# A change to a kernel

A Trainium2 kernel in raw Bass. Each change is traced through the code before it is run; then its result is given, and at the end why.

## The inputs

From the reference program:

~~~python
D_MODEL = 1024
BATCH = 1
SEQ = 512
DEPTH = 2
HEAD_DIM = 64
ATTN_HEADS = 8
ATTN_KV_HEADS = 2
ATTN_GROUP = ATTN_HEADS // ATTN_KV_HEADS
WINDOW = 128
ATTN_BLOCK = 128
ROPE_THETA = 10000.0
RET_HEADS = 4
RET_DK = 64
RET_DV = 64
RET_CHUNK = 128
GLA_HEADS = 4
GLA_DK = 32
GLA_DV = 64
GLA_CHUNK = 64
GLA_GATE_RANK = 16
GLA_GATE_NORMALIZER = 16.0
EPS = 1e-6
ATTN_W = ATTN_HEADS * HEAD_DIM
RET_W = RET_HEADS * RET_DV
GLA_W = GLA_HEADS * GLA_DV
D_MIX = ATTN_W + RET_W + GLA_W
IN_SIZES = (
    ATTN_HEADS * HEAD_DIM, ATTN_KV_HEADS * HEAD_DIM, ATTN_KV_HEADS * HEAD_DIM, ATTN_W,
    RET_HEADS * RET_DK, RET_HEADS * RET_DK, RET_HEADS * RET_DV, RET_W,
    GLA_HEADS * GLA_DK, GLA_HEADS * GLA_DK, GLA_HEADS * GLA_DV, GLA_W,
    GLA_GATE_RANK,
)
D_IN = sum(IN_SIZES)
IN_SPLITS = [int(s) for s in np.cumsum(IN_SIZES)[:-1]]
Q_BLOCK = 128
LN_EPS = 1e-5
RMS_EPS = 1e-5
N_BUCKETS = 32
MAX_DISTANCE = 2048
N_BIAS_COLS = 16
A_HEADS = 4
A_QK = 64
A_V = 128
D_V = 64
def setup_inputs(seed=0):
    out = dict(first_inputs(seed))
    for name, value in second_inputs(seed + 1).items():
        if name != "x":
            out[name + "_2"] = value
    return out
def setup_inputs(seed=0):
    import zlib
    import numpy as np
    out = dict(_drawn_inputs(seed))
    spreads = {}
    factors = {'pre_norm_gain': 3.238,
     'post_norm_gain': 5.763,
     'attn_sinks': 8.0,
     'gla_gate_b': 8.0,
     'gla_norm_gain': 7.901,
     'ev_lambda_2': 3.077,
     'ev_subln_2': 8.0,
     'od_cmp_pe_2': 7.821,
     'od_q_norm_2': 8.0,
     'od_kv_norm_2': 8.0,
     'ffn_conv_b_2': 8.0}
    for name, (base, spread) in spreads.items():
        noise = np.random.default_rng([zlib.crc32(name.encode()), seed]).standard_normal(out[name].shape)
        drawn = base * np.exp(spread * noise) if base else spread * noise
        out[name] = jnp.asarray(drawn.astype(out[name].dtype))
    for name, factor in factors.items():
        out[name] = (out[name] * factor).astype(out[name].dtype)
    return out
~~~

## The kernel

This version passes the check below. Parts that the changes do not touch are left out, as marked.

~~~python
from contextlib import ExitStack
import numpy as np
import concourse.bass as bass
from concourse import mybir
F32 = mybir.dt.float32
F32R = mybir.dt.float32r
I32 = mybir.dt.int32
ACT = mybir.ActivationFunctionType
ALU = mybir.AluOpType
AX = mybir.AxisListType
P = 128
T = 512
B = 128
NB = T // B
D = 1024
KD = D // P
NEG = -1e30
HUGE = 3e38
# ... lines 19 to 24 left out
SLOTS = 4
TILE = T * 4
HSPAN = 896
# ... lines 28 to 30 left out
NTILES = 34
LN_EXP = "natural_log_exp_and_others"
def t5_bucket(dist):
    n = np.maximum(dist, 0)
# ... lines 35 to 43 stand in the diff
    out = {}
    eye = np.eye(P)
    rot = np.zeros((1, P, P))
    for n, half in enumerate((16,)):
        for m in range(P):
            if m % (2 * half) < half:
# ... lines 50 to 67 left out
    q, c = np.arange(P)[:, None], np.arange(2 * B)[None]
    rel = q + B - c
    out["window"] = np.where((rel >= 0) & (rel < 128), 0, NEG)
    out["causal"] = np.where(q + np.arange(T)[None] - 127 >= 0, 0, NEG)
    j, i = np.arange(P)[:, None], np.arange(P)[None]
# ... lines 73 to 80 stand in the diff
    out["onehot"] = np.concatenate(hot, 1)
    return {k: np.ascontiguousarray(v, dtype=f) for k, v in out.items()}
class Side:
    def __init__(self):
        self.given, self.taken, self.last = {}, {}, None
        self.job = self.seg = self.turn = self.group = self.sq = self.step = 0
        self.emptied = {"act": 0, "dve": 0}
        self.first = self.depth = self.base = 0
    def signals(self, sem, n=1):
        self.given[id(sem)] = self.given.get(id(sem), 0) + n
        self.last = (sem, self.given[id(sem)])
        return sem
    def after(self, sem, n=1):
        self.taken[id(sem)] = self.taken.get(id(sem), 0) + n
# ... lines 95 to 99 left out
        self.first, self.depth, self.base = self.job, depth, base
    def bank(self):
        return self.base + (self.job - 1 - self.first) % self.depth
def build(nc, io, cst, out, stop=None):
    ctx = ExitStack()
    with ctx:
# ... lines 106 to 112 left out
        H = sb("H", [KD, T])
        Z = sb("Z", [NTILES, T])
        BIAS = sb("BIAS", [8 * HSPAN])
        RING = sb("RING", [2 * SLOTS, 8, P])
# ... lines 117 to 125 left out
        ROWS = nc.alloc_sbuf_tensor_at("ROWS", [P, NB, D], F32, offset=ends["H"])
# ... lines 127 to 131 left out
            halves.append(nc.alloc_sbuf_tensor_at(f"WTHIRD{at}", [P, 8, P], F32R, offset=ends["BIAS"] + at))
# ... lines 133 to 154 left out
        PS = ctx.enter_context(nc.psum_tensor("PS", [P, 8, T], F32))
# ... lines 156 to 159 left out
        UNIT_MAX = [TINY[:, c:c + 8] for c in (56, 152, 104)]
# ... lines 161 to 177 left out
        DECAY = BIAS[:, 0:2048].rearrange("p (h i) -> p h i", h=4)
        UPPER = BIAS[:, 2048:2560]
        WINDOW = BIAS[:, 2560:2816]
        SUBM = BIAS[:, 2816:3072].rearrange("p (a i) -> p a i", a=2)
        HEADS, HEADS_32 = BIAS[:, 3072:3076], BIAS[:, 3072:3104]
        BREF = BIAS[:, 3104:3168]
# ... lines 184 to 192 stand in the diff
        LAMP = SMALL[:, 600:856]
        CAUSAL = SMALL[:, 0:512]
        KCB = Z[:, 30, 0:124]
        VC = SMALL[0:31, 576:704].rearrange("p (g d) -> p g d", g=2)
# ... lines 197 to 205 left out
        HALVES = [STAT[:, i, :] for i in range(4)]
# ... lines 207 to 211 left out
        def z(i, n=1):
            return Z[:, i, :] if n == 1 else Z[:, i:i + n, :].rearrange("p a t -> p (a t)")
        def ztok(i, tt, c0, n):
            return Z[:, i, tt * P + c0:tt * P + c0 + n]
# ... lines 216 to 235 left out
        SE = [spare(f"SE{i}", ends["S"] + 4 * UNIT_AT[i], [UNIT_AT[i + 1] - UNIT_AT[i]]) for i in range(4)]
# ... lines 237 to 257 left out
        acc_ready, acc_free_act, acc_free_dve = sem("acc_ready"), sem("acc_free_act"), sem("acc_free_dve")
        at_scores, at_scaled, at_exp, at_probs, at_turned, at_turn_free, at_values, at_mixed = (
            sem(f"at_{n}") for n in ("scores", "scaled", "exp", "probs", "turned", "turn_free", "values", "mixed"))
# ... lines 261 to 265 left out
        swa_scores, swa_scaled, swa_exp, swa_recip, swa_probs, swa_turned, swa_turn_free, swa_values, swa_mixed = (
            sem(f"swa_{n}") for n in ("scores", "scaled", "exp", "recip", "probs", "turned", "turn_free", "values", "mixed"))
        ret_scores, ret_masked, ret_values, ret_mixed = (sem(f"ret_{n}") for n in ("scores", "masked", "values", "mixed"))
        gla_far, gla_far_free, gla_own, gla_near, gla_weighed, gla_values, gla_mixed, gla_sums = (
            sem(f"gla_{n}") for n in ("far", "far_free", "own", "near", "weighed", "values", "mixed", "sums"))
# ... lines 271 to 277 left out
        def cols(w, c0, n, k0=0, nk=KD):
# ... lines 279 to 281 left out
        def job(kind, chunks, src, dst, how="copy", by="act", m=P, **more):
            return dict(kind=kind, chunks=chunks, src=src, dst=dst, how=how, by=by, m=m, **more)
        def feat(w, c0, src, dst, m=P, nk=KD, **more):
            chunks = [[cols(w, c0, m, k0, min(8, nk - k0))] for k0 in range(0, nk, 8)]
# ... lines 286 to 296 stand in the diff
                got.append(j)
                got += due
                due = [j.pop("then")(j)] if "then" in j else []
            got += due
            banks = [j for j in got for _ in range(banks_of(j))]
# ... lines 302 to 358 left out
        def out_jobs(w, nk, how):
            if how == "copy":
                return [feat(w, 128 * n, src, z(n), nk=nk, n=n, scale=GB[:, n:n + 1]) for n in range(KD)]
            return [feat(w, 128 * n, mixed_src, X[:, n, :], nk=nk, how="res", by="dve", n=n) for n in range(KD)]
        QA, KA, VA, BQ, BK, BV = 0, 4, 8, 12, 18, 24
        def even_jobs():
            w = io["ev_w_in_2"][0]
# ... lines 366 to 374 stand in the diff
            return woven(jobs)
        CQT, SK, WK, SV, WV, CQ, CKV, KR, QN, QR, KN, MV, CK, CV = 0, 4, 6, 8, 9, 10, 13, 15, 16, 20, 22, 26, 30, 32
        def odd_jobs():
            w, raw = io["od_w_in_2"][0], [X[:, k, :] for k in range(KD)]
            ck, cv = (feat(w, 512 + kv * 128, src, z(d), how="shift", second=z(d + 1)) for kv, d in ((0, CK), (1, CV)))
            cqt = [feat(w, 128 * i, src, z(CQT + i)) for i in range(4)]
            sk, wk = (feat(w, 512 + br * 256, src, z(d), how="swap", second=z(d + 1)) for br, d in ((1, SK), (2, WK)))
            sv, sv_turned, wv, wv_turned = (dict(kind="V", chunks=[], of=j, by="act", how="turned", to=j["dst"]) if n else j
# ... lines 383 to 395 left out
            got = [ck, cv, cqt[0], cqt[1], windows, cqt[2], cq[0], cmp[0], cq[1], cmp[1], cq[2], cmp[2], ckv[0], cmp[3],
# ... lines 397 to 399 left out
        def cmp_jobs():
            got = []
# ... lines 402 to 436 left out
        def half(tile, h, t0, n):
            return Z[64 * (h % 2):64 * (h % 2) + 64, tile, t0:t0 + n]
        def hout(tile, h, b):
            return H[64 * (h % 2):64 * (h % 2) + 64, tile, b * B:b * B + B]
        def unit(groups, turns, values, dst, scale, joint=False, diff=False, gates=None, late=False):
            c, side, at = 0, any(g["side"] for g in groups), 0
            for g in groups:
                g["c"], c = c, c + g["n"]
            n_main = sum(not g["side"] for g in groups)
            softmaxes = []
            if joint:
                softmaxes = [(a, 0, c, a) for a in range(2)]
            else:
                for g in groups:
                    for a in range(2):
                        softmaxes.append((a, g["c"], g["n"], a if g["side"] else 2 * side + n_main * a + at))
# ... lines 453 to 460 stand in the diff
            end = x - stride * n
            cut = slice(x, end if end >= 0 else None, -stride)
            return view[:, cut] if len(view.shape) == 2 else view[:, :, cut]
        def swa_pairs():
            got = []
            for t in range(4):
                for b in range(NB):
                    k0 = max(0, b - 1)
                    n = (b + 1 - k0) * B
                    got.append(dict(t=t, b=b, n=n, q=[half(AQ + t, h, b * B, B) for h in range(2)],
                                    k=[half(AK + (t // 2 + h) % 2, h, k0 * B, n) for h in range(2)], bias=WINDOW[:, 2 * B - n:2 * B],
                                    values=[ztok(AV, kb, 64 * (t // 2), 64) for kb in range(k0, b + 1)]))
# ... lines 473 to 477 left out
        def even_units():
            got = []
            for h0 in (0, 2):
                for b in UNIT_BLOCKS:
                    n = (b + 1) * B
                    bias = back(BFULL4[:, h0:h0 + 2, :], b * B + 127, n)
                    groups = [group([[half(QA + 2 * m + h0 // 2, h, b * B, B)] for h in range(2)],
                                    [[half(KA + 2 * m + h0 // 2, h, 0, n)] for h in range(2)], n, bias) for m in range(2)]
                    turns = fours([(a, kb * B, B) for kb in range(b + 1) for a in range(2)])
                    values = [(a, ztok(VA + h0 + a, kb, 0, P)) for kb in range(b + 1) for a in range(2)]
# ... lines 488 to 506 stand in the diff
            for t in range(4):
                g = t // 2
                for b in UNIT_BLOCKS:
                    n = (b + 1) * B
                    q = [[half(CQT + t, h, b * B, B)] for h in range(2)]
                    rows = [slice(64 * a, 64 * a + 64) for a in range(2)]
                    groups = [group(Z[:, CQT + t, b * B:b * B + B], KCB[:, 62 * g:62 * g + 62], 31,
                                    back(BFULL8[:, 2 * t:2 * t + 2, :], B * b + 480, 31, 16), side=True)]
                    bias = back(BFULL8[:, 2 * t:2 * t + 2, :], B * b + 511, n)
                    groups += [group(q, [[Z[r, kt + (g + a) % 2, 0:n]] for a, r in enumerate(rows)], n, bias) for kt in (SK, WK)]
                    values = [(a, VC[:, g, :]) for a in range(2)]
                    turns = []
# ... lines 519 to 526 left out
            for t in range(4):
                for b in UNIT_BLOCKS:
# ... lines 529 to 532 left out
                    bias = back(CAUSAL, b * B + 127, n).unsqueeze(1).broadcast_to([P, 2, n])
                    turns = fours([(a, kb * B, B) for kb in range(b + 1) for a in range(2)])
                    values = [(a, ztok(MV + t, kb, 64 * a, 64)) for kb in range(b + 1) for a in range(2)]
# ... lines 536 to 613 left out
        GROUPS = [[(4, 1, 0), (2, 0, 16)], [(2, 1, 16)]]
# ... lines 615 to 619 left out
        def split_chunks():
            c, landed, n_jobs, n_used, got = 0, [0] * SLOTS, 0, 0, []
            turn, freed, held = 0, [None] * 6, 0
            for s, l in stages:
                n_jobs += BANKS.get(s, 0)
                first = len(got)
                for j in jobs_of(s, l):
                    for i, parts in enumerate(j["chunks"]):
                        landed[c % SLOTS] += 16 * len(parts)
                        if j["kind"] in "FT":
# ... lines 630 to 640 left out
                            got.append((RING[:, c % SLOTS, 0:parts[0][2] if j["kind"] == "F" else 8, :], (loaded[c % SLOTS], landed[c % SLOTS]), c,
                                        pair, freed[pair]))
                            freed[pair] = done
                        c += 1
                    n_jobs += banks_of(j)
            return got
        N_CONST = [0]
        BIAS_IN = {"even_mix": 16 * 4, "odd_in": 16 * 6, "odd_up": 16 * 6, "odd_mix": 16 * 7}
        C_IN = 16 * 3
        ROWS_IN = 16 * sum(len(g) for g in VECTORS[1:])
        block = ctx.enter_context(nc.Block())
        @block.gpsimd
        def _(pool):
            n_const = [0]
            def load(dst, src):
                n_const[0] += 1
                pool.dma_start(dst, src).then_inc(const_in, 16)
# ... lines 658 to 677 left out
        def _(sp):
# ... lines 679 to 683 left out
            for g, group in enumerate(VECTORS[1:], 1):
                for c0, m, rows in group:
                    r0 = c0 - group[0][0]
                    sp.dma_start(VROWS[r0:r0 + m, g * P:g * P + P], rows).then_inc(rows_in, 16)
            for k in (0, 2, 4, 6):
                sp.dma_start(MOD_W[k], w_mod[k * P:k * P + P, 0:2048]).then_inc(mod_loaded[k], 16)
            for s, l in stages:
                js = jobs_of(s, l)
                n_jobs += BANKS.get(s, 0)
                for n, j in enumerate(js):
                    for parts in j["chunks"]:
# ... lines 695 to 704 left out
                        for d0, m, nk, part in parts:
                            to = RING[:, c % SLOTS, 0:nk, :] if j["kind"] != "T" else \
# ... lines 707 to 724 left out
        def _(pe):
# ... lines 726 to 786 left out
            def row_features(j):
                banks, k, total = [], 0, 2 * len(j["chunks"])
                for parts in j["chunks"]:
                    pair = pairs[at_split[0]]
                    landed[at_chunk[0] % SLOTS] += 16 * len(parts)
                    at_chunk[0] += 1
                    at_split[0] += 1
                    pe.wait_ge(w_split, at_split[0])
                    whi, wlo = (w[pair][:, :, :].rearrange("p (k j) n -> p k (j n)", k=2) for w in (WHI, WLO))
# ... lines 796 to 802 stand in the diff
                            mm(banks[b], lo[:, rows], whi[:, i, :], start=False, stop=False)
                            ins = mm(banks[b], hi[:, rows], wlo[:, i, :], start=False, stop=(k == total - 1))
                            if k == total - 1:
# ... lines 806 to 809 left out
            def linear(jobs, n_inputs, meet=None, lag=LAG, at_step=None, also=None, head=2):
# ... lines 811 to 814 left out
                for j in jobs:
# ... lines 816 to 822 left out
                    if "back" in j:
                        pe.wait_ge(*freed[me.job - 1 - j["back"]])
                    if j["kind"] == "R":
                        ins = mm(bank, j["rot"], j["of"]["dst"], start=True, stop=True)
                    elif j["kind"] == "Q":
                        for i in range(j["n"]):
                            pe.wait_ge(sq_ready, n_sq + j["first"] + i + 1)
# ... lines 830 to 840 left out
                    elif j["kind"] == "F":
                        k, total = 0, sum(parts[0][2] for parts in j["chunks"])
                        for parts in j["chunks"]:
                            nk, i2 = parts[0][2], pairs[at_split[0]]
# ... lines 845 to 860 left out
                    elif j["kind"] == "G":
                        w, nk = slot(j["chunks"][0])
# ... lines 863 to 869 left out
                    elif j["kind"] == "C":
                        if j["kv"] == 0 and j["h"] == 0:
                            pe.wait_ge(cmp_ready, me.after(cmp_ready))
                        for a, parts in enumerate(j["chunks"]):
                            w, nk = slot(parts)
# ... lines 875 to 877 left out
                    elif j["kv"] == 0:
                        w, nk = slot(j["chunks"][0])
                        for i in range(2):
                            ins = mm(bank[:, 0:62], w[:, i, :], H1[:, i, :], start=(i == 0), stop=(i == 1))
                    else:
                        w, nk = slot(j["chunks"][0])
# ... lines 884 to 888 left out
            def last_rows(n_met):
# ... lines 890 to 895 left out
                def row_products(b, h, k, pair):
                    hi, lo = hidden(k)
                    bank, rows = PS[:, 2 * b + h, :], slice(b * B, b * B + B)
# ... lines 899 to 932 left out
            def attention(units):
                def scores(u, g):
                    if g["free"]:
                        pe.wait_ge(at_scaled, g["free"])
# ... lines 937 to 942 stand in the diff
                            out = PS[:, g["bank"], a * g["n"]:(a + 1) * g["n"]] if g["side"] else PS[:, g["bank"] + a, 0:g["n"]]
                            if g["side"] and a:
                                pe.wait_ge(at_scores, g["ready"] - 1)
                            ins = mm(out, g["q"][a][k], g["k"][a][k], start=(k == 0), stop=(k == last))
                            if k == last:
                                ins.then_inc(at_scores, 1)
                def turn(u, i):
# ... lines 950 to 954 left out
                    buf = SE[u["se"]]
                    for x, (a, c, w) in enumerate(u["turns"][i]):
                        c += a * u["width"]
                        ins = nc.tensor.transpose(PS[0:w, TURN_BANK[at], x * B:x * B + B], buf[:, c:c + w], IDN)
                    ins.then_inc(at_turned, 1)
                def values(u):
                    pe.wait_ge(at_turn_free, u["turned"])
                    if u["mixed_before"]:
                        pe.wait_ge(at_mixed, u["mixed_before"])
# ... lines 964 to 969 stand in the diff
                                continue
                            out = PS[:, 7, b * B:b * B + B] if u["diff"] else PS[64 * b:64 * b + 64, u["values_bank"], 0:B]
                            ins = mm(out, v, probs, start=(i < 2), stop=(i >= last))
                            if i >= last:
                                ins.then_inc(at_values, 1)
                def head_sums():
                    pe.wait_ge(at_scaled, units[-1]["groups"][-1]["count"])
# ... lines 977 to 988 left out
                for i in range(-1, n + 4):
                    turns = range(len(units[i - 3]["turns"])) if 0 <= i - 3 < n else []
                    groups = units[i + 1]["groups"] if i + 1 < n else []
# ... lines 992 to 1002 left out
            def swa_lane(l):
# ... lines 1004 to 1020 left out
                def values(i):
# ... lines 1022 to 1043 left out
            def state_lane(l):
# ... lines 1045 to 1098 left out
                def far(qb):
                    for jb in range(qb):
                        pe.wait_ge(*used[-2])
                        k0 = (0, 0, 128, 384)[qb] + jb * B
# ... lines 1103 to 1310 left out
        def _(act):
# ... lines 1312 to 1315 left out
            def take():
                me.emptied_by("act")
                act.wait_ge(acc_ready, me.job)
                return PS[:, me.bank(), :]
            def square(dst, src, k, used):
                if k >= 2:
                    act.wait_ge(*used)
                fn(dst, src, ACT.Square).then_inc(me.signals(sq_ready), 1)
            def rstd(dst, src, eps):
                fn(dst, src, ACT.Ln, bias=eps).then_inc(me.signals(act_step), 1)
                act.wait_ge(*me.last)
                fn(dst, dst, ACT.Exp, scale=-0.5).then_inc(me.signals(rstd_ready), 1)
            def shifted(tiles, bias, split=True):
                for k, t in enumerate(tiles):
                    act.wait_ge(normed, me.after(normed))
                    fn(HI[:, k, :] if split else t, t, ACT.Identity, bias=bias(k), scale=1.0).then_inc(me.signals(hi_ready), 1)
            def shifted_late(k, n, lows):
                act.wait_ge(lo_ready, lows + k + 1)
                fn(X[:, k, :], X[:, k, :], ACT.Identity, bias=LNB[:, n, k:k + 1], scale=1.0).then_inc(me.signals(x_shifted), 1)
            def inputs(tiles, added=False, first=0, to=HI):
                for k, t in enumerate(tiles, first):
# ... lines 1337 to 1352 stand in the diff
                    raw, landed, _, pair, freed = chunks[n_hi[0]]
                    act.wait_ge(*landed)
                    if freed:
                        act.wait_ge(*freed)
                    fn(WHI[pair][:, 0:raw.shape[1], :], raw, ACT.Copy).then_inc(w_hi, 1)
# ... lines 1358 to 1363 left out
            def linear(jobs, l, tail=None, late=None, hold=False, early=False, three=False, to_three=False, loads=None):
                n, upto = 0, at_split[0] + sum(len(j["chunks"]) for j in jobs if j["kind"] in "FT") if hold else len(chunks)
                weights(at_split[0] + 1)
                for i, j in enumerate(jobs):
# ... lines 1368 to 1371 left out
                    if jobs[0]["how"] == "conv" and l == 1 and 2 + KD <= i < 2 + 2 * KD:
                        x = X[:, i - 2 - KD, :]
                        act.wait_ge(*me.last)
                        fn(x, x, ACT.Copy, scale=ALPHA).then_inc(me.signals(x_scaled), 1)
# ... lines 1376 to 1397 left out
                    if j["kind"] == "T":
                        for b in range(NB):
                            bank = take()
                            fn(j["dst"][:, :, b * B:b * B + B], bank.rearrange("p (i n) -> p i n", i=NB), ACT.Copy) \
                                .then_inc(me.signals(acc_free_act), 1)
# ... lines 1403 to 1407 left out
                    how, m = j["how"], j.get("m", P)
                    if "square" in j:
                        fn(NORM_SQ[:, j["square"], :], bank, ACT.Square).then_inc(me.signals(sq_ready), 1)
                    if tail is not None:
                        square(SQS[:, j["n"] % 2, :], bank, j["n"], (sq_used, reused(tail, j["n"])))
                    if how == "copy" and "scale" in j:
                        fn(j["dst"], bank[0:m, :], ACT.Copy, scale=j["scale"]).then_inc(me.signals(acc_free_act), 1)
                    elif how == "copy":
                        fn(j["dst"], bank, ACT.Copy).then_inc(me.signals(acc_free_act), 1)
                    elif how == "halves":
                        if n_halves[0] >= 4:
                            act.wait_ge(halves_used, n_halves[0] - 3)
                        to = HALVES[n_halves[0] % 4]
                        n_halves[0] += 1
                        for q in range(4):
                            other = 32 * (q ^ 1)
                            fn(to[32 * q:32 * q + 32, :], bank[other:other + 32, :], ACT.Copy).then_inc(me.signals(act_step), 1)
                        fn(j["dst"], bank, ACT.Copy).then_inc(me.signals(acc_free_act), 1)
                    elif how == "gates":
                        act.wait_ge(gates_open, j["l"] + 1)
                        for q in range(4):
                            r = slice(32 * q, 32 * q + m)
                            fn(j["dst"][r, :], bank[r, :], ACT.Copy).then_inc(me.signals(act_step if q < 3 else acc_free_act), 1)
                    elif how == "silu":
                        fn(j["dst"], bank, ACT.Silu).then_inc(me.signals(acc_free_act), 1)
                    elif how == "shift":
                        for a, to in enumerate((j["dst"], j["second"])):
                            r = slice(64 * a, 64 * a + 64)
                            fn(to[0:64, :], bank[r, :], ACT.Copy).then_inc(me.signals(act_step), 1)
                            fn(to[64:128, 0:T - 1], bank[r, 1:T], ACT.Copy) \
                                .then_inc(me.signals(acc_free_act if a else act_step), 1)
                    elif how == "rstd":
                        a = 0 if j["first"] == 0 else 1
                        fn(NORM_RS[:, a, :], bank, ACT.Ln, bias=EPS5).then_inc(me.signals(acc_free_act), 1)
                        if a:
                            act.wait_ge(*me.last)
                            fn(NORM_RS, NORM_RS, ACT.Exp, scale=-0.5).then_inc(me.signals(rstd_ready), 1)
                    elif how == "swap":
# ... lines 1446 to 1448 left out
                        fn(j["dst"], bank, ACT.Copy).then_inc(me.signals(acc_free_act), 1)
                    elif how == "sigmoid":
                        fn(j["to"], bank[:, 0:96], ACT.Sigmoid).then_inc(me.signals(acc_free_act), 1)
# ... lines 1452 to 1456 left out
                    elif how == "kct":
                        fn(KCB, X[:, 0, 0:124], ACT.Copy, scale=0.0).then_inc(me.signals(act_step), 1)
                        act.wait_ge(*me.last)
                        for n in range(4):
                            g, a = n // 2, n % 2
                            r, c = slice(64 * a, 64 * a + 64), 62 * g + 31 * a
                            fn(KCB[r, c:c + 31], bank[r, 31 * g:31 * g + 31], ACT.Copy) \
                                .then_inc(me.signals(act_step if n < 3 else acc_free_act), 1)
                    elif how == "vc":
                        fn(VC, bank[0:31, 0:128].rearrange("p (g d) -> p g d", g=2), ACT.Copy) \
                            .then_inc(me.signals(acc_free_act), 1)
                    elif how == "conv":
                        fn(GPAD[:, n % 2, 2:T + 2], bank, ACT.Copy).then_inc(me.signals(acc_free_act), 1)
# ... lines 1470 to 1480 left out
            def attention(units):
# ... lines 1482 to 1488 left out
                def collect(u, i):
# ... lines 1490 to 1492 left out
                    if ring >= 10:
                        act.wait_ge(at_values, OWNER[ring - 10]["done"])
                    fn(ET_SLOTS[(u["place"] + i) % 10][0:w, 0:len(four), :],
                        PS[0:w, TURN_BANK[at], 0:len(four) * B].rearrange("p (x q) -> p x q", x=len(four)), ACT.Copy) \
                        .then_inc(at_turn_free, 1)
# ... lines 1498 to 1503 stand in the diff
                    for k in range(4):
                        fn(SQ4[:, k, :], H[:, k, :], ACT.Square).then_inc(me.signals(sq_ready), 1)
                def head_rstd():
                    act.wait_ge(sub_sums, 1)
                    fn(RSUB, PS[:, 0, :], ACT.Ln, bias=EPS5).then_inc(me.signals(act_step), 1)
                    act.wait_ge(*me.last)
                    fn(RSUB, RSUB, ACT.Exp, scale=-0.5).then_inc(me.signals(sub_rstd), 1)
# ... lines 1511 to 1514 left out
                for i in range(n + 5):
                    exps = range(len(units[i - 1]["softmaxes"])) if 0 <= i - 1 < n else []
                    turns = range(len(units[i - 3]["turns"])) if 0 <= i - 3 < n else []
# ... lines 1518 to 1570 left out
            def state_lane(l):
# ... lines 1572 to 1602 left out
                def mod_copied(g):
                    act.wait_ge(mod_used, steps_through(l, g))
                    rows = 32 * GROUPS[l][g][0]
# ... lines 1606 to 1685 left out
            for n_met, (s, l) in enumerate(stages, 1):
# ... lines 1687 to 1692 left out
                if s == "mod":
# ... lines 1694 to 1723 left out
                    for group in VECTORS[1:]:
                        c0, n = group[0][0], sum(n for _, n, _ in group)
# ... lines 1726 to 1791 left out
        def _(dve):
# ... lines 1793 to 1824 left out
            def turned_by_halves(j):
                d, to = j["of"]["dst"], HALVES[n_halves[0] % 4]
# ... lines 1827 to 1877 left out
            def last_rows():
                def bank(b, h):
                    return PS[:, 2 * b + h, :]
                def stored_rows(b):
                    rows = [ROWS[:, b, h * T:h * T + T] for h in range(2)]
# ... lines 1883 to 1900 left out
            def weights(upto):
                while n_lo[0] < min(upto, len(chunks)):
                    raw, i2 = chunks[n_lo[0]][0], chunks[n_lo[0]][3]
                    nk = raw.shape[1]
# ... lines 1905 to 1907 left out
            def linear(jobs, l, tail=None, hold=False, three=False, to_three=False):
                n, upto = 0, at_split[0] + sum(len(j["chunks"]) for j in jobs if j["kind"] in "FT") if hold else len(chunks)
                weights(at_split[0] + 1)
                for i, j in enumerate(jobs):
# ... lines 1912 to 1951 left out
                    elif j["how"] == "res":
                        bank = take()
                        dve.wait_ge(*me.last)
                        stt(j["dst"], j["dst"], ALPHA, bank, ALU.mult, ALU.add).then_inc(me.signals(acc_free_dve), 1)
# ... lines 1956 to 1958 left out
                        elif 1 < j["n"] < KD - 1:
                            dve.wait_ge(*me.last)
                            tt(XSUM, XSUM, j["dst"], ALU.add).then_inc(me.signals(dve_step), 1)
            def attention(units):
                def scaled(u):
                    if u["before"]:
                        dve.wait_ge(at_turned, u["before"]["turned"])
                    buf, nmax = SE[u["se"]][:, 0:2 * u["width"]].rearrange("p (a t) -> p a t", a=2), UNIT_MAX[u["n"] % 3]
                    if u["n"] >= 3:
                        dve.wait_ge(at_exp, every[u["n"] - 3]["exps"])
                    for n, g in enumerate(u["groups"]):
                        dve.wait_ge(at_scores, g["ready"])
# ... lines 1971 to 1981 stand in the diff
                    dve.wait_ge(at_exp, u["exps"])
                    k = len(u["softmaxes"])
                    nc.vector.reciprocal(rden[:, 0:k], den[:, 0:k]).then_inc(me.signals(dve_step), 1)
                    dve.wait_ge(*me.last)
# ... lines 1986 to 2004 left out
                    for a, c, w, at in u["softmaxes"]:
                        c += a * u["width"]
                        ts(buf[:, c:c + w], buf[:, c:c + w], rden[:, at:at + 1], None, ALU.mult).then_inc(me.signals(at_probs), 1)
                def head_scaled():
                    dve.wait_ge(sub_spread, 1)
                    dve.wait_ge(*me.last)
                    for k in range(4):
                        stt(H[:, k, :], H[:, k, :], SUBG, PS[:, k, :], ALU.mult, ALU.mult).then_inc(me.signals(normed), 1)
# ... lines 2013 to 2035 left out
                        nc.vector.tensor_tensor_reduce(PAIR_S[:, r, a, 0:n], PS[:, a, 0:n], u["bias"], -64 ** -0.5,
                                                       SINKS[:, h0 + a:h0 + a + 1], ALU.add, ALU.min,
                                                       NMAX[:, 2 * r + a:2 * r + a + 1]).then_inc(swa_scaled, 1)
# ... lines 2039 to 2049 left out
            def state_lane(l):
# ... lines 2051 to 2071 left out
                def decays():
# ... lines 2073 to 2081 left out
                    k0 = 0
# ... lines 2083 to 2089 left out
                def decayed():
# ... lines 2091 to 2094 left out
                    k0 = 0
# ... lines 2096 to 2236 left out
            def angles(which):
# ... lines 2238 to 2241 left out
                for n in which:
                    r, c, turns = z(23 + 3 * n), z(24 + 3 * n), z(25 + 3 * n)
# ... lines 2244 to 2423 left out
~~~

## The check

Each version is built for the chip and then run in the instruction-level simulator with its race detector on. The run must end, and the outputs must be finite and agree with the reference within bounds. A version can fail by a data race, a semaphore race, a deadlock, NaN or inf, wrong values, a read of memory that it has not written, or a refusal by the build. The simulator fills memory that was never written with NaN and refuses most reads of bytes that still belong to an earlier tile.

## Change 1, to the kernel above

~~~diff
--- before.py
+++ after.py
@@ -35,9 +35,9 @@
     nf = np.maximum(n, 1).astype(np.float32)
     large = 16 + (np.log(nf / np.float32(16)) / np.float32(np.log(2048 / 16)) * np.float32(16)).astype(np.int32)
     return np.where(n < 16, n, np.minimum(large, 31))
-VECS = [(-511, 511, lambda d: d >= 0), (-127, 255, lambda d: (d >= 0) & (d <= 128)),
-        (-127, 511, lambda d: (d >= 0) & (d % 4 == 0)), (-127, 511, lambda d: (d >= 0) & (d % 16 == 0))]
-VEC_AT = np.cumsum([0] + [b - a + 1 for a, b, _ in VECS])
+VECS = [(-511, 511, 1, lambda d: d >= 0), (-127, 255, 1, lambda d: (d >= 0) & (d <= 128)),
+        (-31, 127, 4, lambda d: d >= 0), (-31, 127, 4, lambda d: (d >= 0) & (d % 16 == 0))]
+VEC_AT = np.cumsum([0] + [b - a + 1 for a, b, _, _ in VECS])
 VEC_LEN = int(VEC_AT[-1])
 def constants():
     f = np.float32
@@ -73,8 +73,8 @@
     out["sub"] = np.stack([(j // SUB < i // SUB), (j // SUB == i // SUB) & (i >= j)], 1)
     out["heads"] = (p[:, None] // 32 == np.arange(32)[None])
     hot = []
-    for a, b, ok in VECS:
-        d = np.arange(a, b + 1)
+    for a, b, step, ok in VECS:
+        d = step * np.arange(a, b + 1)
         h = np.zeros((BUCKETS + 1, len(d)))
         h[np.where(ok(d), t5_bucket(d), BUCKETS), np.arange(len(d))] = 1
         hot.append(h)
@@ -184,9 +184,8 @@
         ROPE = BIAS[:, 3584:5632].rearrange("p (a t) -> p a t", a=4)
         GK1 = BIAS[:, 5632:6400]
         BFULL4 = BIAS[:, 0:2048].rearrange("p (h x) -> p h x", h=4)
-        BD4 = BIAS[:, 3072:5120].rearrange("p (h x) -> p h x", h=4)
+        BDIL = BIAS[:, 3072:4096].rearrange("p (h br x) -> p h br x", h=4, br=2)
         BWIN = BIAS[:, 2048:3072].rearrange("p (h x) -> p h x", h=4)
-        BD16 = BIAS[:, 5120:7168].rearrange("p (h x) -> p h x", h=4)
         BFULL8 = BIAS[:, :].rearrange("p (h x) -> p h x", h=8)
         TABLE = SMALL[0:33, 0:16]
         GWB = [SMALL[:, 32 + 128 * l:160 + 128 * l] for l in range(LAYERS)]
@@ -286,11 +285,12 @@
             return job("F", chunks, src, dst, m=m, **more)
         def banks_of(j):
             return {"M": 0, "N": 0, "T": NB}.get(j["kind"], 1)
-        def rows_of(w, starts, nk, src, tile):
+        def rows_of(w, starts, nk, src, tile, classes=False):
             n = T // len(starts)
             chunks = [[(a * n, n, 2, w[k * P:k * P + 2 * P, c0:c0 + n].rearrange("(k p) n -> p k n", p=P))
                        for a, c0 in enumerate(starts)] for k in range(0, nk, 2)]
-            return job("T", chunks, src, Z[:, tile:tile + NB, :], how="rows")
+            return job("T", chunks, src, Z[:, tile:tile + NB, :], how="rows",
+                       rows=[slice(b, T, NB) if classes else slice(b * B, b * B + B) for b in range(NB)])
         def woven(jobs):
             got, due = [], []
             for j in jobs:
@@ -366,9 +366,9 @@
             jobs = [feat(w, 128 * i, src, z(QA + i)) for i in range(4)]
             jobs += [feat(w, 512 + 128 * i, src, z(KA + i)) for i in range(4)]
             jobs.append(rows_of(w, (1024,), KD, src, VA))
-            jobs.append(rows_of(w, (2048, 2816), KD, src, BV))
+            jobs.append(rows_of(w, (2816, 3584), KD, src, BV + 2, classes=True))
             for br in range(3):
-                if br == 2:
+                if br == 0:
                     jobs += turned_jobs([feat(w, 2048 + 768 * br + 128 * i, src, z(BV + 2 * br + i)) for i in range(2)])
                 jobs += [feat(w, 1536 + 768 * br + 128 * i, src, z(BQ + 2 * br + i)) for i in range(2)]
                 jobs += [feat(w, 1792 + 768 * br + 128 * i, src, z(BK + 2 * br + i)) for i in range(2)]
@@ -453,8 +453,10 @@
                     at += not g["side"]
             return dict(groups=groups, turns=turns, values=values, dst=dst, scale=scale, joint=joint, diff=diff, gates=gates,
                         late=late, width=c, side=side, n_main=n_main, softmaxes=softmaxes)
-        def group(q, k, n, bias, side=False):
-            return dict(q=q, k=k, n=n, bias=bias, side=side)
+        def group(q, k, n, bias, side=False, classes=False):
+            return dict(q=q, k=k, n=n, bias=bias, side=side, classes=classes)
+        def by_class(view):
+            return view.rearrange("p (j r) -> p r j", r=4)
         def fours(blocks):
             return [blocks[i:i + 4] for i in range(0, len(blocks), 4)]
         def back(view, x, n, stride=1):
@@ -488,19 +490,19 @@
                     got.append(unit(groups, turns, values, H[:, h0:h0 + 2, b * B:b * B + B], 64 ** -0.5, diff=True))
             for t in range(2):
                 for b in UNIT_BLOCKS:
-                    groups, turns, values, c = [], [], [], 0
-                    for br, view in ((0, BWIN), (1, BD4), (2, BD16)):
-                        k0 = max(0, b - 1) if br == 0 else 0
-                        n = (b + 1 - k0) * B
-                        groups.append(group([[half(BQ + 2 * br + t, h, b * B, B)] for h in range(2)],
-                                            [[half(BK + 2 * br + t, h, k0 * B, n)] for h in range(2)],
-                                            n, back(view[:, 2 * t:2 * t + 2, :], (b - k0) * B + 127, n), side=br == 0))
-                        for kb in range(k0, b + 1):
-                            for a in range(2):
-                                turns.append((a, c + (kb - k0) * B, B))
-                                values.append((a, ztok(BV + 2 * br + t, kb, 64 * a, 64)))
-                        c += n
-                    got.append(unit(groups, fours(turns), values, H[:, 4 + t, b * B:b * B + B], 64 ** -0.5, joint=True))
+                    k0, w = max(0, b - 1), 32 * (b + 1)
+                    n = (b + 1 - k0) * B
+                    groups = [group([[by_class(half(BQ + t, h, b * B, B))] for h in range(2)],
+                                    [[half(BK + t, h, k0 * B, n)] for h in range(2)], n,
+                                    back(BWIN[:, 2 * t:2 * t + 2, :], (b - k0) * B + 127, n), side=True),
+                              group([[[half(BQ + 2 * br + t, h, b * B, B)[:, r:B:4] for r in range(4)] for br in (1, 2)] for h in range(2)],
+                                    [[[half(BK + 2 * br + t, h, 0, T)[:, r:4 * w:4] for r in range(4)] for br in (1, 2)] for h in range(2)],
+                                    2 * w, BDIL[:, 2 * t:2 * t + 2, :, slice(w - 1, None, -1)], classes=True)]
+                    turns = fours([(a, (kb - k0) * B, B) for kb in range(k0, b + 1) for a in range(2)]) \
+                        + [[(a, n + x * w, w) for x in range(2) for a in range(2)]]
+                    values = [(a, [ztok(BV + t, kb, 64 * a, 64)]) for kb in range(k0, b + 1) for a in range(2)] \
+                        + [(a, [ztok(BV + 2 * br + t, r, 64 * a, 64)[0:w] for r in range(4)]) for br in (1, 2) for a in range(2)]
+                    got.append(unit(groups, turns, values, by_class(H[:, 4 + t, b * B:b * B + B]), 64 ** -0.5, joint=True))
             return got
         def odd_units():
             got = []
@@ -796,7 +798,7 @@
                     for i in range(2):
                         hi, lo = j["src"](k)
                         for b in range(NB):
-                            rows = slice(b * B, b * B + B)
+                            rows = j["rows"][b]
                             if k == 0:
                                 banks.append(begin("act"))
                             mm(banks[b], hi[:, rows], whi[:, i, :], start=(k == 0), stop=False)
@@ -937,6 +939,16 @@
                     if u["gates"] and g["side"]:
                         mm(PS[:, g["bank"], 0:2 * g["n"]], g["q"], g["k"], start=True, stop=True).then_inc(at_scores, 2)
                         return
+                    if g["classes"]:
+                        w = g["n"] // 2
+                        for br in range(2):
+                            for r in range(4):
+                                for a in range(2):
+                                    out = PS[32 * r:32 * r + 32, g["bank"] + a, br * w:br * w + w]
+                                    ins = mm(out, g["q"][a][br][r], g["k"][a][br][r], start=True, stop=True)
+                                    if br and r == 3:
+                                        ins.then_inc(at_scores, 1)
+                        return
                     last = len(g["q"][0]) - 1
                     for k in range(last + 1):
                         for a in range(2):
@@ -964,6 +976,17 @@
                     blocks = [(ET_SLOTS[(u["place"] + i) % 10][0:w, x, :]) for i, four in enumerate(u["turns"])
                               for x, (a, c, w) in enumerate(four)]
                     last = len(blocks) - 2
+                    if u["joint"]:
+                        for i in range(0, len(blocks), 2):
+                            n = len(u["values"][i][1])
+                            for r in range(n):
+                                columns = slice(r * B // n, (r + 1) * B // n)
+                                for a in range(2):
+                                    ins = mm(PS[64 * a:64 * a + 64, 7, columns], u["values"][i + a][1][r], blocks[i + a][:, columns],
+                                             start=(i == 0), stop=(i == last), skip_group_check=True)
+                                    if i == last and r == n - 1:
+                                        ins.then_inc(at_values, 1)
+                        return
                     for a in range(2) if u["diff"] else [None]:
                         for i, ((b, v), probs) in enumerate(zip(u["values"], blocks)):
                             if a is not None and b != a:
@@ -1337,16 +1360,18 @@
                     if added:
                         act.wait_ge(normed, me.after(normed))
                     fn(to[:, k, :], t, ACT.Copy).then_inc(me.signals(hi_ready), 1)
-            def hankel(view, vec, c0, start):
+            def hankel(view, vec, c0, start, step=1):
                 n_bias[0] += 1
                 act.dma_start(view, bass.AP(tensor=SCR.tensor, offset=c0 * VEC_LEN + int(VEC_AT[vec]) + start,
-                                            ap=[[1, P], [VEC_LEN, view.shape[1]], [1, view.shape[2]]])) \
+                                            ap=[[step, view.shape[0]], [VEC_LEN, view.shape[1]], [1, view.shape[2]]])) \
                     .then_inc(bias_in, 16)
             def bias_tables():
                 hankel(BFULL4, 0, 0, 511 - 127)
-                hankel(BWIN, 1, 4, 0)
-                hankel(BD4, 2, 8, 0)
-                hankel(BD16, 3, 12, 0)
+                for r in range(4):
+                    rows = slice(32 * r, 32 * r + 32)
+                    hankel(BWIN[rows], 1, 4, r, 4)
+                    for br in range(2):
+                        hankel(BDIL[rows, :, br], 2 + br, 8 + 4 * br, 0)
             n_bias, n_hi, at_split, chunks = [0], [0], [0], split_chunks()
             def weights(upto):
                 while n_hi[0] < min(upto, len(chunks)):
@@ -1498,6 +1523,8 @@
                 def mixed(u):
                     act.wait_ge(at_values, u["done"])
                     out = PS[:, 7, 0:2 * B].rearrange("p (a q) -> p a q", a=2) if u["diff"] else PS[:, u["values_bank"], 0:B]
+                    if u["joint"]:
+                        out = out.rearrange("p (r j) -> p r j", r=4)
                     fn(u["dst"], out, ACT.Copy).then_inc(me.signals(at_mixed), 1)
                 def squares():
                     act.wait_ge(*me.last)
@@ -1971,11 +1998,13 @@
                         for a in range(2):
                             at = u["softmaxes"][a if u["joint"] else 2 * n + a][3]
                             score = PS[:, g["bank"], a * g["n"]:(a + 1) * g["n"]] if g["side"] else PS[:, g["bank"] + a, 0:g["n"]]
-                            first = HUGE
+                            first, to = HUGE, buf[:, a, g["c"]:g["c"] + g["n"]]
+                            if g["classes"]:
+                                score, to = (x.rearrange("p (br i) -> p br i", br=2) for x in (score, to))
                             if u["joint"] and n:
                                 dve.wait_ge(at_scaled, g["count"] - 3 + a)
                                 first = nmax[:, at:at + 1]
-                            nc.vector.tensor_tensor_reduce(buf[:, a, g["c"]:g["c"] + g["n"]], score, g["bias"][:, a, :], -u["scale"],
+                            nc.vector.tensor_tensor_reduce(to, score, g["bias"][:, a], -u["scale"],
                                                            first, ALU.add, ALU.min, nmax[:, at:at + 1]).then_inc(at_scaled, 1)
                 def normalise(u):
                     buf, den, rden = SE[u["se"]], UNIT_DEN[u["n"] % 3], UNIT_RDEN[u["n"] % 2]
~~~

### Trace

1. The hunks in order.
- `VECS` gains a step field. Vectors 2 and 3 become 159 entries each.
- `constants` builds one-hot columns at `step * arange`.
- `BDIL` (BIAS 3072:4096) replaces `BD4` and `BD16`.
- `rows_of` gains `classes` and a `rows` list.
- `even_jobs` makes class-ordered V for branches 1 and 2, and turned V for branch 0.
- `group` gains `classes`, and `by_class` is new.
- `even_units` has two groups per joint unit instead of three.
- PE `row_features` takes `j["rows"][b]`. PE `scores` gains a class branch with 32-partition outputs. PE `values` gains a joint branch.
- Act `hankel` gains a step, and `bias_tables` issues DMAs in loops on `bias_in`.
- Act `mixed` rearranges its output. DVE `scaled` uses 3-D views.

2. Vector lengths are 1023, 383, 159 and 159, so `VEC_LEN` = 1724. For `BDIL`, row 32r+j, column x holds entry j+x, with largest index 31+127 = 158, inside 159. The distance in classes is -31+j+x. The slice `slice(w - 1, None, -1)` with w = 32(b+1) gives x = w-1-c, hence 32b+j-c. For b=0 the range is -31..31, and for b=3 it is -31..127. Values are right.

3. Window table: `hankel(BWIN[rows], 1, 4, r, 4)` puts entry r+4j+x in row 32r+j. That row is query 4j+r. The largest index is 127+255 = 382, inside 383. `by_class` on q orders rows as r, then j, so the two agree. `BDIL` takes 4·2·128 = 1024 columns, after `BWIN`'s 2048:3072; there is no overlap.

4. V layout. The T job starts at (2816, 3584), 256 columns each, so four tiles BV+2..BV+5. Branch 1 is BV+2+t and branch 2 is BV+4+t, matching `ztok(BV + 2 * br + t, r, ...)`. `slice(b, T, NB)` gives tokens b, b+4, ..., 128 of them; `[0:w]` takes keys 4j+r with j<w. Branch 0 is turned into BV and BV+1 from column 2048. Other callers of `rows_of` get contiguous rows, so `j["rows"]` exists for them.

5. Are the class scores legal? The outputs are `PS[32 * r:32 * r + 32, g["bank"] + a, ...]`. Starts are 0/32/64/96, which the Trainium skill's tensor-engine page names as column tiles. Head a=0 uses SBUF rows 0:64 in one bank and a=1 uses rows 64:128 in the other, so no two row tiles share a bank. Branches 0 and 1 write columns 0:w and w:2w, each with its own `start=True` and no later accumulation, so cleared bits do no harm. At b=3, 2w = 256 columns. The last matmul of each a carries the increment: two in all, as before.

6. DVE: for n=1 the wait is `g["count"] - 3 + a`. With the group's own two increments at count-1 and count, the previous group's are count-3 and count-2. For a=0 the wait covers the first, for a=1 the second; `nmax` chains correctly. Score, `to` and `g["bias"][:, a]` are all [128, 2, w].

7. Turns and values. At b=0: window n=128 gives one turn of two blocks, then one of four blocks with w=32. At b=2: n=256 gives four blocks, then four of width 96. Block pairs are window kb for (0,1), then branch 1, then branch 2, the same order as `u["values"]`. The first window pair writes all 128 columns with `start=True` per 64-partition half, and later pairs add onto 32-column parts. The last pair increments `at_values` at r=3 for each a, two in all. `mixed` reads (r j) and writes `by_class(H...)`, undoing the order. The assignment of `values_bank` is left out; the new code writes bank 7, and nothing printed contradicts that.

8. Bias DMAs. Each `hankel` ends `.then_inc(bias_in, 16)`. Before: `BFULL4`, `BWIN`, `BD4`, `BD16` make 4 DMAs, 64 in all, exactly `BIAS_IN = {"even_mix": 16 * 4, ...}`. After: 1 + 4·(1 + 2) = 13 DMAs, 208 in all. Does a hunk alter `BIAS_IN`? None does: it still reads 64 for even_mix, 96 for odd_in and odd_up, 112 for odd_mix. The later entries presuppose that two more loads, then one more, follow the first four.

9. What does 64 mean now? The 13 DMAs are issued together from Act with no wait printed between them. By the Trainium skill's DMA page, completion is not FIFO per issuing engine, and engine completions of later DMAs can fill the count when several share one semaphore. So `bias_in` >= 64 may be met by many mixes of the thirteen. Four full completions, or partial increments of all, both reach it. The same holds for 96 and 112, since 208 exceeds them.

10. Could another line close this? The lines that wait on `bias_in` are left out, as is any use of `n_bias` beyond its increment. `BIAS_IN` keyed by stage is the only printed table of the targets, and its first entry equals the old count. A hidden use of `n_bias[0]` cannot be assumed. With the wait at 64, DVE's read of `g["bias"]` in `scaled` is not ordered after the last nine or so writes into `BWIN` and `BDIL`. That is also a data race, but it comes after the ambiguous wait itself.

11. Remaining places. `BFULL8` spans all of BIAS for the odd layer, and its target 112 is already passed by the even tables, so that phase would also be open. Width c = n+2w is at most 512, down from 1280, so the `SE` buffers hold it.

12. Weighing: class arithmetic, PSUM tiling, score counts and value order agree. The fault is the count: 13 DMAs against a target for 4. The wait at even_mix can be met by different increments, so the forecast is a semaphore race reported there. A data race on the bias tables is the near alternative, and a hidden count check in the build a lesser one.

Verdict before the run: it fails with a semaphore race (chance of passing: 12 in 100).

### Result

The version was refused by the build.

~~~text
AssertionError: matmul: the stationary operand (lhsT) lowers to [[17408, 64], [1, 4], [4, 32]], which must be a [K, M] pattern with exactly one free dimension (got 3 dims including the partition dim); slice or rearrange lhsT so its free dims merge (the compiler back end: "RHS AP can only have one free dimension")
  line 726, in build: @block.tensor
  line 1312, in _: attention(UNITS[s])
  line 1019, in attention: scores(units[i + 1], groups[x])
  line 958, in scores: ins = mm(out, g["q"][a][k], g["k"][a][k], start=(k == 0), stop=(k == last))
~~~

## Trying a fix

The build refuses a stationary operand with two free dimensions, `[1, 4], [4, 32]`: four classes at step 1, then 32 queries at step 4, on 64 partitions. The call is the generic `mm(out, g["q"][a][k], g["k"][a][k], ...)` in `scores`. Its operand is the window group's `by_class(half(BQ + t, h, b * B, B))`, the line of `even_units` that set this off. Step 1 can not merge outside step 4, so one matmul can not permute the queries. A repair has to give each class its own 32-column operand and 32-partition output, as the dilated group does, with two increments and the wait between heads kept. Contiguous queries would disagree with the class-ordered window table. Step 8's fault stands too: 13 bias loads against 4, so every target in `BIAS_IN` needs nine more. Joint `values` also names bank 7 where `mixed` reads `u["values_bank"]`; both should use one name.

~~~diff
--- before.py
+++ after.py
@@ -493,5 +493,5 @@
                     k0, w = max(0, b - 1), 32 * (b + 1)
                     n = (b + 1 - k0) * B
-                    groups = [group([[by_class(half(BQ + t, h, b * B, B))] for h in range(2)],
+                    groups = [group([[half(BQ + t, h, b * B, B)[:, r:B:4] for r in range(4)] for h in range(2)],
                                     [[half(BK + t, h, k0 * B, n)] for h in range(2)], n,
                                     back(BWIN[:, 2 * t:2 * t + 2, :], (b - k0) * B + 127, n), side=True),
@@ -648,5 +648,5 @@
             return got
         N_CONST = [0]
-        BIAS_IN = {"even_mix": 16 * 4, "odd_in": 16 * 6, "odd_up": 16 * 6, "odd_mix": 16 * 7}
+        BIAS_IN = {"even_mix": 16 * 13, "odd_in": 16 * 15, "odd_up": 16 * 15, "odd_mix": 16 * 16}
         C_IN = 16 * 3
         ROWS_IN = 16 * sum(len(g) for g in VECTORS[1:])
@@ -940,4 +940,13 @@
                         mm(PS[:, g["bank"], 0:2 * g["n"]], g["q"], g["k"], start=True, stop=True).then_inc(at_scores, 2)
                         return
+                    if u["joint"] and g["side"]:
+                        for a in range(2):
+                            if a:
+                                pe.wait_ge(at_scores, g["ready"] - 1)
+                            for r in range(4):
+                                out = PS[32 * r:32 * r + 32, g["bank"], a * g["n"]:(a + 1) * g["n"]]
+                                ins = mm(out, g["q"][a][r], g["k"][a][0], start=True, stop=True)
+                            ins.then_inc(at_scores, 1)
+                        return
                     if g["classes"]:
                         w = g["n"] // 2
@@ -983,5 +992,5 @@
                                 columns = slice(r * B // n, (r + 1) * B // n)
                                 for a in range(2):
-                                    ins = mm(PS[64 * a:64 * a + 64, 7, columns], u["values"][i + a][1][r], blocks[i + a][:, columns],
+                                    ins = mm(PS[64 * a:64 * a + 64, u["values_bank"], columns], u["values"][i + a][1][r], blocks[i + a][:, columns],
                                              start=(i == 0), stop=(i == last), skip_group_check=True)
                                     if i == last and r == n - 1:
~~~

Each window operand is now one free dimension of 32 columns at step 4, and class r lands in partitions 32r to 32r+31, as `BWIN` and `mixed` expect. The increments per group stay two, and the second head still waits for the first in their shared bank. The 13 even loads give 208, and the later targets rise by the same nine. The main risks are left-out lines that fix the bias counts or the vector lengths, and a fault further on that the refusal hid. Chance of passing: 70 in 100.

The patched version passed the check.

The patch cures the fault: `scores` issues four window matmuls per head, and the check passes; the patched version was not run on a chip. "A repair has to give each class its own 32-column operand" is too strong: query tiles stored in class order would also serve. That would avoid the six extra matmuls per joint unit. Neither the new `BIAS_IN` targets nor the `values_bank` line was tested alone, and the latter's assignment is left out.

## Why change 1 failed

The deciding rule comes from the build's message: a stationary operand is a [K, M] pattern with exactly one free dimension. Before the change, the window query was the plain `half(BQ + 2 * br + t, h, b * B, B)` with `br` 0, whose 128 contiguous columns are one free dimension. The dilated group's `[:, r:B:4]` slices also keep to the rule, each with a single step of 4.

On a chip. The build refuses this version, so no program exists and nothing reaches a chip.

The trace in hindsight. Step 3 stopped too early. It cited "`by_class` on q orders rows as r, then j" and checked only that the order matched the window table. The legality of that view as a stationary operand was never asked. Step 5 asked "Are the class scores legal?" but looked only at the class branch, while the window group went through the general `mm` call.

Steps 8 to 10 counted 13 DMAs against the target of 64 correctly. That is a second fault if the left-out waits on `bias_in` take their counts from `BIAS_IN`, and the patched version then removes it with `16 * 13`, `16 * 15`, `16 * 15` and `16 * 16`; its effect was not run. Ranking it first was the error, since a build refusal precedes any simulator race.

Step 7 is loose in two places. "Later pairs add onto 32-column parts" holds only for the two branch pairs: from b=1 on, the second window pair has one value tile per head and adds onto all 128 columns. It also let bank 7 stand in `values` although `mixed` reads `u["values_bank"]` for a joint unit. The patched version names `u["values_bank"]` in both; whether the two ever differ rests on a left-out line.

To carry over. When a change rearranges or strides a matmul's stationary operand, write its pattern as step and count pairs and confirm that the free part merges into one dimension, before weighing any run-time fault such as a DMA count.
